# A change to a kernel

A Trainium2 kernel in Tile. Each change is traced through the code before it is run; then its result is given, and at the end why.

## The inputs

From the reference program:

~~~python
D_MODEL = 1024
BATCH = 1
SEQ = 128
DEPTH = 1
DEC_BATCH = 1
DEC_SEQ = 2048
PAST_LEN = 128
GRID_W = 64
D_MIX = D_MODEL
A_W = D_MIX // 4
B_W = D_MIX // 4
B_GROUPS = 4
B_HD = B_W // B_GROUPS
CHUNK = 128
C_W = D_MIX // 2
C_HEADS = 8
C_HD = C_W // C_HEADS
WIN_ROWS = 8
WIN_COLS = 16
Q_BLOCK = WIN_COLS
K_BLOCK = 2 * WIN_COLS
N_COL_BLOCKS = GRID_W // Q_BLOCK
CONV_K = 3
ALPHA = (2 * DEPTH) ** 0.25
BETA = (8 * DEPTH) ** -0.25
ATTN_SCALE = C_HD ** -0.5
NEG_INF = -1e30
_BRANCH_WIDTHS = (A_W, A_W, A_W, A_W, B_W, B_W, B_W, C_W, C_W, C_W, C_W)
IN_W = sum(_BRANCH_WIDTHS)
SPLIT_POINTS = tuple(sum(_BRANCH_WIDTHS[:i + 1]) for i in range(len(_BRANCH_WIDTHS) - 1))
kernel_name = "hybrid_dit_conv_gmlp_natten_step"
_first_inputs = setup_inputs
_narrow_inputs = setup_inputs
~~~

The reference program's inputs, by name, type and shape:

~~~text
x_prompt: float32 [1, 128, 1024]
x_sample: float32 [1, 2048, 1024]
cache_k: float32 [1, 1, 128, 8, 64]
cache_v: float32 [1, 1, 128, 8, 64]
c: float32 [1, 1024]
c_ctx: float32 [1024]
w_ada: float32 [1, 1024, 3072]
b_ada: float32 [1, 3072]
w_in: float32 [1, 1024, 3840]
conv_w: float32 [1, 3, 256]
gmlp_ln_g: float32 [1, 256]
gmlp_ln_b: float32 [1, 256]
w_spatial: float32 [1, 4, 128, 128]
b_spatial: float32 [1, 4, 128]
rpb: float32 [1, 8, 15, 31]
w_out: float32 [1, 1024, 1024]
ln_g: float32 [1, 1024]
ln_b: float32 [1, 1024]
~~~

## The kernel

This version passes the check below. Parts that the changes do not touch are left out, as marked.

~~~python
from contextlib import ExitStack
import numpy as np
import concourse.bass as bass
import concourse.tile as tile
import concourse.bass_isa as bass_isa
from concourse import mybir
from concourse.masks import make_identity
from concourse._compat import with_exitstack
F32 = mybir.dt.float32
F32R = mybir.dt.float32r
F16 = mybir.dt.float16
BF16 = mybir.dt.bfloat16
I32 = mybir.dt.int32
AF = mybir.ActivationFunctionType
ALU = mybir.AluOpType
AX = mybir.AxisListType
PSUM = bass.MemoryType.PSUM
DRAM = bass.MemoryType.DRAM
P = 128
D = 1024
KB = 8
LAT = 2048
CTX = 128
TOK = LAT + CTX
NT = TOK // P
HEADS = 8
ALPHA = 2.0 ** 0.25
EPS = 1e-5
TILES = [(0, 512), (512, 512), (1024, 512), (1536, 512), (2048, 128)]
# ... lines 30 to 35 stand in the diff
RSL = 767
RSP = 1008
RB_ROW0 = [0, 4, 12, 20]
RB_NROW = [11, 15, 15, 12]
COL0 = [0, 8, 24, 32]
UNITS = [(rb, j) for rb in range(4) for j in range(4)]
MASK_OFF = [0, 3 * 352, 3 * (352 + 480)]
MASK_N = 3 * (352 + 480 + 384)
def window_masks():
    import ml_dtypes
    m = np.full((P, MASK_N), -1e30, np.float32)
    for rb, rk in ((0, 0), (1, 1), (3, 2)):
        for j, jk in ((0, 0), (1, 1), (3, 2)):
            for q in range(P):
                r, c = rb * 8 + q // 16, j * 16 + q % 16
                r0 = min(max(r - 4, 0), 24)
                c0 = min(max(c - 8, 0), 48)
# ... lines 53 to 58 left out
def hybrid_step(ctx: ExitStack, tc: tile.TileContext, x_prompt, x_sample, cache_k, cache_v, c, c_ctx,
                w_ada, b_ada, w_in, conv_w, gln_g, gln_b, w_sp, b_sp, rpb, w_out, ln_g, ln_b, masks,
                y_prompt, y_sample, new_k, new_v):
    nc = tc.nc
    V, S, G, PE, SP = nc.vector, nc.scalar, nc.gpsimd, nc.tensor, nc.sync
    def open_pool(name, bufs=1, **kw):
        g = tc.tile_pool(name=name, bufs=bufs, **kw)
        return g, g.__enter__()
    def close_pool(g):
        g.__exit__(None, None, None)
    ctx.enter_context(tc.manual_schedule())
    dram = ctx.enter_context(tc.tile_pool(name="scr", bufs=1, space=DRAM))
    rp_d = dram.tile([HEADS, RP], F32, name="rp_d")
    rs_d = dram.tile([HEADS, P, RSP], F32, name="rs_d")
    v_d = dram.tile([LAT, 4, 256], F16, name="v_d")
    y_d = dram.tile([8, P, TOK], F32, name="y_d")
    g_d = dram.tile([4, D], F32, name="g_d")
    cons = ctx.enter_context(tc.tile_pool(name="cons", bufs=1, side="left"))
    wr = ctx.enter_context(tc.tile_pool(name="wr", bufs=3, side="left"))
    wst = ctx.enter_context(tc.tile_pool(name="wst", bufs=1, side="left"))
    brA = ctx.enter_context(tc.tile_pool(name="brA", bufs=1, side="left"))
    tmpA = ctx.enter_context(tc.tile_pool(name="tmpA", bufs=1, side="left"))
    yst = ctx.enter_context(tc.tile_pool(name="yst", bufs=2, side="left"))
    ident = cons.tile([P, P], F32, name="ident")
    make_identity(nc, ident)
    scal = cons.tile([P, 320], F32, name="scal")
    ncol = [0]
    def col(n=1):
        i = ncol[0]
# ... lines 88 to 95 stand in the diff
        V.tensor_scalar(out=inv, in0=b, scalar1=2.0 ** -14, scalar2=None, op0=ALU.mult)
        V.reciprocal(out=s, in_=inv)
        return s, inv
    def mul(*xs, const=None):
        o = col()
        if len(xs) == 1:
            V.tensor_scalar(out=o, in0=xs[0], scalar1=const, scalar2=None, op0=ALU.mult)
        else:
            V.tensor_scalar(out=o, in0=xs[0], scalar1=xs[1], scalar2=1.0 if const is None else const,
                            op0=ALU.mult, op1=ALU.mult)
        return o
    def all_max(x, n=1):
        o = col(n)
        G.partition_all_reduce(o, x, P, bass_isa.ReduceOp.absmax)
        return o
    def rsqrt(v, y, t):
        V.tensor_scalar(out=t.bitcast(I32), in0=v.bitcast(I32), scalar1=1, scalar2=None,
                        op0=ALU.logical_shift_right)
        V.tensor_scalar(out=y.bitcast(I32), in0=t.bitcast(I32), scalar1=-1, scalar2=0x5F3759DF,
                        op0=ALU.mult, op1=ALU.add)
        for _ in range(3):
            V.tensor_tensor(out=t, in0=y, in1=y, op=ALU.mult)
            V.scalar_tensor_tensor(out=t, in0=t, scalar=-0.5, in1=v, op0=ALU.mult, op1=ALU.mult)
            V.scalar_tensor_tensor(out=y, in0=t, scalar=1.5, in1=y, op0=ALU.add, op1=ALU.mult)
    def w_dma(pool, c0, n, tag):
# ... lines 121 to 133 stand in the diff
            G.tensor_tensor(out=w[:, 1], in0=st, in1=w[:, 0], op=ALU.subtract)
# ... lines 135 to 147 stand in the diff
    def x_load(i):
# ... lines 149 to 171 stand in the diff
    SP.dma_start(out=sc[:, :, 1], in_=c_ctx.rearrange("(k p) -> p k", p=P))
    bt = modp.tile([16, P], F32, name="bt")
    SP.dma_start(out=bt, in_=b_ada[0, 0:2 * D].rearrange("(b p) -> b p", p=P))
    S.activation(out=sct, in_=sc, func=AF.Tanh, scale=0.5)
    V.tensor_scalar(out=sct, in0=sct, scalar1=0.5, scalar2=0.5, op0=ALU.mult, op1=ALU.add)
    V.tensor_tensor(out=sc, in0=sc, in1=sct, op=ALU.mult)
    sc4 = cons.tile([P, KB, 4], F32R, name="sc4")
# ... lines 179 to 240 stand in the diff
    mm = all_max(mm, 2)
    b1, b2 = col(), col()
# ... lines 243 to 274 stand in the diff
            S.activation(out=hf[:, a], in_=tp[:, a], func=AF.Identity, scale=modT[:, 8 + k, m:m + 1],
                         bias=modT[:, k, m:m + 1])
        hv = hf[:, 0:g * n].rearrange("p (g n) -> p g n", g=g)
        hi = h_hi[:, k0:k0 + g, t0:t0 + n]
        V.tensor_copy(hi, hv)
        G.tensor_tensor(out=h_lo[:, k0:k0 + g, t0:t0 + n], in0=hv, in1=hi, op=ALU.subtract)
    side = []
    acc = [0.0]
    period = [1e9]
    def tick(ns):
        if not side:
            return
        acc[0] += ns
        while side and acc[0] >= period[0]:
            acc[0] -= period[0]
            side.pop(0)()
    def flush():
        while side:
            side.pop(0)()
    def proj(ps, w, mov, n):
        for k in range(KB):
            for i, (a, b) in enumerate(((0, h_hi), (0, h_lo), (1, h_hi))):
                PE.matmul(out=ps, lhsT=w[:, a, k, :], rhs=mov(b, k), start=(k == 0 and i == 0),
                          stop=(k == KB - 1 and i == 2))
                tick(n / 2.4)
    def nat(t0, n):
        return lambda b, k: b[:, k, t0:t0 + n]
    def tokproj(ps, w, i):
        for k in range(KB):
            for q, (a, b) in enumerate(((h_hi, 0), (h_hi, 1), (h_lo, 0))):
                PE.matmul(out=ps, lhsT=a[:, k, i * P:(i + 1) * P], rhs=w[:, b, k, :],
                          start=(k == 0 and q == 0), stop=(k == KB - 1 and q == 2))
                tick(256 / 2.4)
    def gate(ps, wd, n, pool, nm):
        th = pool.tile([P, 512], F32, name=nm, tag=nm)
        S.activation(out=th[:, :n], in_=ps, func=AF.Tanh, scale=wd["ch"])
        V.scalar_tensor_tensor(out=th[:, :n], in0=th[:, :n], scalar=1.0, in1=ps, op0=ALU.add, op1=ALU.mult)
        return th
    wV = []
    def dma_wv(p):
        wV.append(w_dma(brA, VV0 + 256 * p, 256, "z"))
    def split_wv(p):
        w_split(wV[p], xp.tile([P, 2, KB, 256], F16, name="wV", tag="wB", bufs=4), False)
        w_scale(wV[p])
    jobs = []
    for hp in range(4):
        jobs += [("q", hp, Q0 + P * hp), ("k", hp, K0 + P * hp), ("gc", hp, GC + P * hp)]
        cb = hp // 2
        if hp % 2 == 0:
            jobs += [("xa", cb, XA + P * cb), ("ca", cb, CA + P * cb)]
        else:
            jobs += [("ba", cb, BA + P * cb), ("ga", cb, GA + P * cb)]
    wj = {}
    def job_dma(n):
        if n < len(jobs):
            wj[n] = w_dma(wst, jobs[n][2], P, "wstage")
    def job_max(n):
        if n < len(jobs):
            w_max(wj[n])
    def job_split(n):
# ... lines 335 to 382 stand in the diff
            for i in range(n // P):
                for g in range(2):
                    PE.matmul(out=sps[64 * g:64 * g + 64, i * P:(i + 1) * P],
                              lhsT=vln[i][:, cb * P + 64 * g:cb * P + 64 * g + 64],
                              rhs=wspT[:, 2 * cb + g, :], start=True, stop=True)
            yb = yst.tile([P, 512], F32, name="yb", tag="yst")
            for i in range(n // P):
                V.tensor_tensor(out=yb[:, i * P:(i + 1) * P], in0=sps[:, i * P:(i + 1) * P], in1=bsb[:, cb, :], op=ALU.add)
            V.scalar_tensor_tensor(out=yb[:, :n], in0=yb[:, :n], scalar=wB["g%d" % cb]["cu"], in1=ug[:, cb, :n],
# ... lines 392 to 443 stand in the diff
            G.tensor_scalar(out=vl, in0=vl, scalar1=mv[:, i, 2:3], scalar2=mv[:, i, 3:4], op0=ALU.mult, op1=ALU.add)
# ... lines 445 to 452 stand in the diff
            proj(ups[:, :n], wug["u"][:, :, :, cb * P:cb * P + P], nat(t0, n), n)
            gps = bps.tile([P, 512], F32, name="gps", tag="pj", bufs=3)
# ... lines 455 to 493 stand in the diff
    def bound(am):
        b = col()
        V.tensor_scalar(out=b, in0=am, scalar1=b2, scalar2=1.02, op0=ALU.mult, op1=ALU.mult)
# ... lines 497 to 503 stand in the diff
        hv = v_ctx[:, 2 * p:2 * p + 2, :]
        cvs = cv_sb[:, 256 * p:256 * p + 256].rearrange("t (a b) -> t a b", a=2)
        S.activation(out=hv[:, :, 0:P], in_=cvs, func=AF.Copy, scale=s_v)
        V.scalar_tensor_tensor(out=hv[:, :, P:256], in0=cvs, scalar=s_v, in1=hv[:, :, 0:P], op0=ALU.mult, op1=ALU.subtract)
    prep_v(0)
    prep_v(1)
    for p in range(2):
        cv = wV[p]["cv"]
        for i in range(NT):
            if p == 0 and i == 1:
                spatial(*pend.pop())
            vps = bps.tile([P, 256], F32, name="vvps", tag="vps")
            tokproj(vps, wV[p]["w"], i)
            if i < NT - 1:
                vt = xp.tile([P, 2, 256], F16, name="vt", bufs=3)
            else:
                vt = v_pr[:, 2 * p:2 * p + 2, :]
            pv2 = vps.rearrange("t (a b) -> t a b", a=2)
            S.activation(out=vt[:, :, 0:P], in_=pv2, func=AF.Copy, scale=cv)
            V.scalar_tensor_tensor(out=vt[:, :, P:256], in0=pv2, scalar=cv, in1=vt[:, :, 0:P], op0=ALU.mult, op1=ALU.subtract)
            if i < NT - 1:
                SP.dma_start(out=v_d[i * P:(i + 1) * P, 2 * p:2 * p + 2, :], in_=vt)
            else:
                nv = xp.tile([P, 256], F32, name="nv", tag="hf", bufs=2)
                S.activation(out=nv, in_=vps, func=AF.Copy, scale=wV[p]["c"])
                SP.dma_start(out=new_v[0, 0, :, 4 * p:4 * p + 4, :].rearrange("t h d -> t (h d)"), in_=nv)
    flush()
    close_pool(pg)
    close_pool(xg)
    ag, ap = open_pool("attn", side="right")
    pg, aps = open_pool("aps", bufs=1, space=PSUM)
    QS = ap.tile([P, 2, TOK], F16, name="QS")
    KH = ap.tile([P, 2, TOK + CTX], F16, name="KH")
    KL = ap.tile([P, 2, TOK + CTX], F16, name="KL")
    VW = ap.tile([P, 8, 4, 256], F16, name="VW")
    sgc = ap.tile([P, TOK], F32, name="sgc")
    TB = ap.tile([P, 4, 608], F32, name="TB")
    PH = ap.tile([P, 3, 2 * 640], F16, name="PH")
    msk = ap.tile([P, MASK_N], BF16, name="msk")
    SP.dma_start(out=msk, in_=masks)
    G.memset(TB, 0.0)
    G.memset(PH, 0.0)
    z = brA.tile([P, 2180], F32, name="z", tag="z")
    G.memset(z, 0.0)
    def zr(t0, n):
        o = 1 if t0 < LAT else 2
        return z[:, t0 + o:t0 + o + n]
    def unit_view(b, k, rb):
        return b[:, k, rb * 512:(rb + 1) * 512].rearrange("p (r j c) -> p j r c", r=8, j=4)
    def qmov(t0, n):
        if t0 < LAT:
            return lambda b, k: unit_view(b, k, t0 // 512)
        return nat(t0, n)
# ... lines 557 to 569 left out
    def scale_raw(sig):
        for h in range(2):
            G.tensor_scalar(out=raws[h], in0=raws[h], scalar1=sig, scalar2=1.0, op0=ALU.mult, op1=ALU.mult)
# ... lines 573 to 575 left out
    def make_tables(u):
# ... lines 577 to 584 left out
        for h in range(2):
            G.tensor_tensor(out=TB[:, tslot(u) + h, P:P + n], in0=raws[h][:, off:off + n],
                            in1=msk[:, mo:mo + n], op=ALU.add)
    class Attn:
# ... lines 589 to 609 left out
        def scores(self, u):
# ... lines 611 to 630 left out
            for h in range(2):
# ... lines 632 to 638 left out
                else:
                    V.tensor_reduce(out=sm[:, 0:1], in_=s, op=ALU.max, axis=AX.X)
                    src = s
                V.tensor_scalar(out=sm[:, 1:2], in0=sm[:, 0:1], scalar1=st_["isig"], scalar2=-1.0, op0=ALU.mult, op1=ALU.mult)
                S.activation(out=pt[:, :P + n], in_=src, func=AF.Exp, bias=sm[:, 1:2], scale=st_["isig"], accum_out=sm[:, 2:3])
                out.append((pt, sm, n))
            self.p[u] = out
        def split(self, u):
            pr = self.p.pop(u)
# ... lines 648 to 652 left out
            for pt, sm, n in pr:
                S.activation(out=pt[:, :P + n], in_=pt[:, :P + n], func=AF.Copy, scale=sm[:, 3:4])
            ts = []
            for pt, sm, n in pr:
# ... lines 657 to 661 left out
                G.tensor_tensor(out=lo, in0=pt[:, :P + n], in1=hi, op=ALU.subtract)
                t = ap.tile([P, 10, P], F16, name="ptr", bufs=4)
                SP.dma_start_transpose(out=t[:, 0:2 * w // P, :], in_=PH[:, b, 0:2 * w])
                ts.append(t)
            self.pt[u] = (ts, w // P, n)
        def values(self, u):
            t, nch, n = self.pt.pop(u)
            hp = self.hp
            o = aps.tile([P, P], F32, name="o", tag="o")
            for ch in range(nch):
                if ch == 0:
                    vt, kk = (v_ctx if u < 16 else v_pr)[:, hp, :], P
                else:
                    rb, j = UNITS[u]
                    vt, kk = VW[:, RB_ROW0[rb] // 4 + ch - 1, j, :], min(P, n - (ch - 1) * P)
                for i, (a, b) in enumerate(((0, 0), (0, 1), (1, 0))):
                    for h in range(2):
                        PE.matmul(out=o[64 * h:64 * h + 64, :], lhsT=vt[0:kk, a * P + 64 * h:a * P + 64 * h + 64],
                                  rhs=t[h][0:kk, b * nch + ch, :], start=(ch == 0 and i == 0),
                                  stop=(ch == nch - 1 and i == 2))
# ... lines 682 to 690 left out
            else:
                ys = yst.tile([P, P], F32, name="yp", tag="yst")
                V.scalar_tensor_tensor(out=ys, in0=o, scalar=st_["cpv"], in1=sgc[:, LAT:TOK], op0=ALU.mult, op1=ALU.mult)
                SP.dma_start(out=y_d[4 + hp, :, LAT:TOK], in_=ys)
    post = {}
    def open_out():
        close_pool(ag)
        post["og"], post["op"] = open_pool("outp", side="right")
        post["wo"] = post["op"].tile([P, 2, KB, D], F32R, name="wo")
        wo_dma(0)
        wo_dma(1)
    def wo_dma(k):
        if k < KB:
            post[k] = post["op"].tile([P, D], F32, name="wos", tag="wos", bufs=2)
            SP.dma_start(out=post[k], in_=w_out[0, k * P:(k + 1) * P, :])
    def wo_split(k):
        st = post.pop(k)
        wo = post["wo"]
        S.activation(out=wo[:, 0, k, :], in_=st, func=AF.Copy)
        V.tensor_tensor(out=wo[:, 1, k, :], in0=st, in1=wo[:, 0, k, :].bitcast(F32), op=ALU.subtract)
        wo_dma(k + 2)
    later = []
    cidx = 0
    while cidx < len(jobs):
        kind, idx, _ = jobs[cidx]
        wd = wj[cidx]
        w = wd["w"]
        if kind == "q":
            if idx == 0:
                load_raw(0)
                gather_v(0)
            s_q, inv_q = pow2(bound(wd["am"]), 1.0)
# ... lines 723 to 729 stand in the diff
            wd["ch"] = mul(wd["c"], const=0.5)
        if kind == "ba":
            wa_ = wj[cidx]
            wg_ = wj[cidx + 1]
            wg_["ch"] = mul(wg_["c"], const=0.5)
            cvts = {}
            def conv(ti):
                if ti >= len(TILES):
                    return
                t0, n = TILES[ti]
                zb = t0 + (0 if t0 < LAT else 1)
                ct = tmpA.tile([P, 512], F32, name="cvt", bufs=2)
                for q in range(3):
                    o = ct if q == 0 else tmpA.tile([P, 512], F32, name="c2")
                    G.tensor_scalar(out=o[:, :n], in0=z[:, zb + q:zb + q + n], scalar1=conv_sb[:, idx, q:q + 1], scalar2=1.0,
                                    op0=ALU.mult, op1=ALU.mult)
                    if q:
                        G.tensor_tensor(out=ct[:, :n], in0=ct[:, :n], in1=o[:, :n], op=ALU.add)
                cvts[ti] = ct
            conv(0)
        for ti, (t0, n) in enumerate(TILES):
            if kind == "ba":
                p1 = aps.tile([P, 512], F32, name="p1", tag="pj", bufs=PJ)
                proj(p1[:, :n], wa_["w"], nat(t0, n), n)
                cvt = cvts.pop(ti)
                conv(ti + 1)
                V.scalar_tensor_tensor(out=cvt[:, :n], in0=p1[:, :n], scalar=wa_["c"], in1=cvt[:, :n], op0=ALU.mult, op1=ALU.mult)
                p2 = aps.tile([P, 512], F32, name="p2", tag="pj", bufs=PJ)
                proj(p2[:, :n], wg_["w"], nat(t0, n), n)
                th = gate(p2[:, :n], wg_, n, tmpA, "th")
                ya = yst.tile([P, 512], F32, name="ya", tag="yst")
                V.scalar_tensor_tensor(out=ya[:, :n], in0=th[:, :n], scalar=wg_["ch"], in1=cvt[:, :n], op0=ALU.mult, op1=ALU.mult)
                SP.dma_start(out=y_d[idx, :, t0:t0 + n], in_=ya[:, :n])
                if ti == 0:
                    job_max(cidx + 2)
                elif ti == 1:
                    job_split(cidx + 2)
                    job_dma(cidx + 3)
                elif ti == 3:
                    job_max(cidx + 3)
                continue
            ps = aps.tile([P, 512], F32, name="pj", tag="pj", bufs=PJ)
            ps = ps[:, :n]
            mov = qmov(t0, n) if kind in ("q", "gc") else nat(t0, n)
            proj(ps, w, mov, n)
            if kind == "q":
                S.activation(out=QS[0:64, 0, t0:t0 + n], in_=ps[0:64], func=AF.Copy, scale=cq[0:64])
                S.activation(out=QS[64:128, 1, t0:t0 + n], in_=ps[64:128], func=AF.Copy, scale=cq[64:128])
                V.scalar_tensor_tensor(out=QS[64:128, 0, t0:t0 + n], in0=ps[0:64], scalar=cq[0:64],
                                       in1=QS[0:64, 0, t0:t0 + n], op0=ALU.mult, op1=ALU.subtract)
                V.scalar_tensor_tensor(out=QS[0:64, 1, t0:t0 + n], in0=ps[64:128], scalar=cq[64:128],
                                       in1=QS[64:128, 1, t0:t0 + n], op0=ALU.mult, op1=ALU.subtract)
            elif kind == "k":
                for h in range(2):
                    a = slice(64 * h, 64 * h + 64)
                    S.activation(out=KH[a, h, t0:t0 + n], in_=ps[a], func=AF.Copy, scale=ckk[a])
                    V.scalar_tensor_tensor(out=KL[a, h, t0:t0 + n], in0=ps[a], scalar=ckk[a], in1=KH[a, h, t0:t0 + n],
                                           op0=ALU.mult, op1=ALU.subtract)
                rng = {1: (0, 1024), 3: (1024, 2048)}.get(ti)
                if ti == 0:
                    cps = aps.tile([P, P], F32, name="cps", tag="o")
                    PE.transpose(cps, ckt, ident)
                    for h in range(2):
                        a = slice(64 * h, 64 * h + 64)
                        S.activation(out=KH[a, h, TOK:], in_=cps[a], func=AF.Copy, scale=s_k[a])
                        V.scalar_tensor_tensor(out=KL[a, h, TOK:], in0=cps[a], scalar=s_k[a], in1=KH[a, h, TOK:],
                                               op0=ALU.mult, op1=ALU.subtract)
                if ti == 4:
                    rng = (2048, TOK + CTX)
                    kp = tmpA.tile([P, P], F32, name="kp", tag="th")
                    S.activation(out=kp, in_=ps, func=AF.Copy, scale=wd["c"])
                    def put_k(kp=kp, idx=idx):
                        kps = aps.tile([P, P], F32, name="kps", tag="o")
                        PE.transpose(kps, kp, ident)
                        kpt = tmpA.tile([P, P], F32, name="kpt", tag="c2")
                        S.activation(out=kpt, in_=kps, func=AF.Copy)
                        SP.dma_start(out=new_k[0, 0, :, 2 * idx:2 * idx + 2, :].rearrange("t h d -> t (h d)"), in_=kpt)
                    later.append(put_k)
# ... lines 808 to 858 left out
    pg, ops = open_pool("ops", bufs=3, space=PSUM)
    gam = o2.tile([P, D], F32, name="gam")
    bet = o2.tile([P, D], F32, name="bet")
    SP.dma_start(out=gam, in_=ln_g[0:1, :].broadcast_to([P, D]))
    SP.dma_start(out=bet, in_=ln_b[0:1, :].broadcast_to([P, D]))
# ... lines 864 to 866 left out
        SP.dma_start(out=g_, in_=g_d[m:m + 1, :].broadcast_to([P, D]))
        g2 = o2.tile([P, D], F32, name="g2", tag="r", bufs=3)
        SP.dma_start(out=g2, in_=g_d[2 + m:3 + m, :].broadcast_to([P, D]))
        G.tensor_tensor(out=g_, in0=g_, in1=g2, op=ALU.add)
# ... lines 871 to 876 left out
        SP.dma_start(out=yf, in_=y_d[:, :, i * P:(i + 1) * P].rearrange("f p t -> p f t"))
        xts[i] = o2.tile([P, D], F32, name="xr", bufs=3)
        SP.dma_start(out=xts[i], in_=src_rows(i))
# ... lines 880 to 885 left out
        S.activation(out=yh[:, 0], in_=yf, func=AF.Copy)
        V.tensor_tensor(out=yh[:, 1], in0=yf, in1=yh[:, 0].bitcast(F32), op=ALU.subtract)
# ... lines 888 to 891 left out
    for i in range(NT):
        out_split(i + 1)
        out_load(i + 2)
        yh, xt = yhs.pop(i), xts.pop(i)
        ps = ops.tile([P, 2, 512], F32, name="ps")
# ... lines 897 to 902 left out
        st = o2.tile([P, 2, 6], F32, name="ost", bufs=2)
# ... lines 904 to 909 left out
        mv = o2.tile([P, 6], F32, name="omv", bufs=2)
        V.bn_aggr(out=mv[:, 0:2], in_=st)
        V.tensor_scalar(out=mv[:, 1:2], in0=mv[:, 1:2], scalar1=EPS, scalar2=None, op0=ALU.add)
        rsqrt(mv[:, 1:2], mv[:, 2:3], mv[:, 3:4])
        V.tensor_scalar(out=mv[:, 4:5], in0=mv[:, 0:1], scalar1=mv[:, 2:3], scalar2=-1.0, op0=ALU.mult, op1=ALU.mult)
        S.activation(out=r, in_=r, func=AF.Identity, scale=mv[:, 2:3], bias=mv[:, 4:5])
        G.tensor_tensor(out=r, in0=r, in1=gam, op=ALU.mult)
        G.tensor_tensor(out=r, in0=r, in1=bet, op=ALU.add)
        dst = y_sample[0, i * P:(i + 1) * P, :] if i < NT - 1 else y_prompt[0]
        SP.dma_start(out=dst, in_=r)
# ... lines 920 to 926 left out
def kernel(**inputs):
# ... lines 928 to 936 left out
    for name, a in vals.items():
        arrays[f"in_{name}_dram"] = a
        args.append(nc.dram_tensor(f"in_{name}_dram", a.shape, _mybir.dt.from_np(a.dtype), kind="ExternalInput").ap())
    for i, (shape, dtype) in enumerate(_OUTS):
        dt = _mybir.dt.from_np(_np.dtype(dtype))
        args.append(nc.dram_tensor(f"out_{i}_dram", shape, dt, kind="ExternalOutput").ap())
# ... lines 943 to 946 left out
~~~

## The check

Each version is built for the chip and then run in the instruction-level simulator with its race detector on. The run must end, and the outputs must be finite and agree with the reference within bounds. A version can fail by a data race, a semaphore race, a deadlock, NaN or inf, wrong values, a read of memory that it has not written, or a refusal by the build. The simulator fills memory that was never written with NaN and refuses most reads of bytes that still belong to an earlier tile. Tile gives a tile its slot at its first write; tiles of one tag take their slots in the order in which the code first writes them, while other ready work may be reordered; a deadlock over slots is found when the kernel is built.

## Change 1, to the kernel above

~~~diff
--- before.py
+++ after.py
@@ -30,6 +30,7 @@
 XA, BA, CA, GA, U0, V0, GB = 0, 256, 512, 768, 1024, 1280, 1536
 Q0, K0, VV0, GC = 1792, 2304, 2816, 3328
 PJ = 3
+WA_BUFS = 14
 PITCH = 32
 RP = 800
 RAWN = 528
@@ -88,8 +89,8 @@
         ncol[0] += n
         assert ncol[0] <= 320
         return scal[:, i:i + n]
-    def pow2(bound, floor):
-        b, inv, s = col(), col(), col()
+    def pow2(bound, floor, n=1):
+        b, inv, s = col(n), col(n), col(n)
         V.tensor_scalar(out=b, in0=bound, scalar1=floor, scalar2=None, op0=ALU.max)
         V.tensor_scalar(out=b.bitcast(I32), in0=b.bitcast(I32), scalar1=0x7F800000, scalar2=None,
                         op0=ALU.bitwise_and)
@@ -121,13 +122,16 @@
         st = pool.tile([P, KB, n], F32, name="wstage", tag=tag)
         SP.dma_start(out=st, in_=w_in[0, :, c0:c0 + n].rearrange("(k p) f -> p k f", p=P))
         return dict(st=st)
-    def w_max(d):
-        am = col()
-        V.tensor_reduce(out=am, in_=d["st"], op=ALU.max, apply_absolute_value=True, axis=AX.XY)
-        d["am"] = all_max(am)
+    def w_max(*ds):
+        am = col(len(ds))
+        for i, d in enumerate(ds):
+            V.tensor_reduce(out=am[:, i:i + 1], in_=d["st"], op=ALU.max, apply_absolute_value=True, axis=AX.XY)
+        am = all_max(am, len(ds))
+        s, inv = pow2(am, 1e-30, len(ds))
+        for i, d in enumerate(ds):
+            d["am"], d["s"], d["inv"] = am[:, i:i + 1], s[:, i:i + 1], inv[:, i:i + 1]
     def w_split(d, w, pool_engine):
-        s, inv = pow2(d["am"], 1e-30)
-        st = d.pop("st")
+        st, s = d.pop("st"), d["s"]
         if pool_engine:
             G.tensor_scalar(out=st, in0=st, scalar1=s, scalar2=1.0, op0=ALU.mult, op1=ALU.mult)
             S.activation(out=w[:, 0], in_=st, func=AF.Copy)
@@ -135,13 +139,13 @@
         else:
             S.activation(out=w[:, 0], in_=st, func=AF.Copy, scale=s)
             V.scalar_tensor_tensor(out=w[:, 1], in0=st, scalar=s, in1=w[:, 0], op0=ALU.mult, op1=ALU.subtract)
-        d["w"], d["inv"] = w, inv
+        d["w"] = w
     def w_scale(d):
         d["c"] = mul(d["inv"], inv_h)
     conv_sb = cons.tile([P, 2, 3], F32, name="conv_sb")
     xg, xp = open_pool("xphase", side="right")
     mg, modp = open_pool("modp", side="left")
-    pg, mps = open_pool("mps", space=PSUM)
+    pg, bps = open_pool("bps", bufs=2, space=PSUM)
     def src_rows(i):
         return x_sample[0, i * P:(i + 1) * P, :] if i < NT - 1 else x_prompt[0]
     xn_t = {}
@@ -149,23 +153,17 @@
         xt = xp.tile([P, D], F32, name="xt", bufs=8)
         SP.dma_start(out=xt, in_=src_rows(i))
         xn_t[i] = xt
-    mvs = {}
-    def x_stats(i, b, nb):
-        if b == 0:
-            mvs["x"] = xp.tile([P, 4, 4], F32, name="mv", bufs=2)
-        mv = mvs["x"]
+    def x_stats(i, mv):
         st = xp.tile([P, 2, 6], F32, name="bst", bufs=2)
         for q in range(2):
             V.bn_stats(out=st[:, q, :], in_=xn_t[i][:, q * 512:(q + 1) * 512])
-        V.bn_aggr(out=mv[:, b, 0:2], in_=st)
-    def x_norm(i0, nb):
-        mv = mvs["x"][:, 0:nb]
+        V.bn_aggr(out=mv[:, 0:2], in_=st)
+    def ln_chain(mv):
         V.tensor_scalar(out=mv[:, :, 1], in0=mv[:, :, 1], scalar1=EPS, scalar2=None, op0=ALU.add)
         rsqrt(mv[:, :, 1], mv[:, :, 2], mv[:, :, 3])
         V.scalar_tensor_tensor(out=mv[:, :, 3], in0=mv[:, :, 0], scalar=-1.0, in1=mv[:, :, 2], op0=ALU.mult, op1=ALU.mult)
-        for b in range(nb):
-            x_ = xn_t[i0 + b]
-            S.activation(out=x_, in_=x_, func=AF.Identity, scale=mv[:, b, 2:3], bias=mv[:, b, 3:4])
+    def x_norm(i, mv):
+        S.activation(out=xn_t[i], in_=xn_t[i], func=AF.Identity, scale=mv[:, 2:3], bias=mv[:, 3:4])
     sc = modp.tile([P, KB, 2], F32, name="sc")
     sct = modp.tile([P, KB, 2], F32, name="sct")
     SP.dma_start(out=sc[:, :, 0], in_=c[0].rearrange("(k p) -> p k", p=P))
@@ -179,62 +177,74 @@
     S.activation(out=sc4[:, :, 0:2], in_=sc, func=AF.Copy)
     V.tensor_tensor(out=sc4[:, :, 2:4], in0=sc, in1=sc4[:, :, 0:2].bitcast(F32), op=ALU.subtract)
     wB = {}
-    modT_ps = mps.tile([P, 16, 4], F32, name="modT_ps")
-    bT_ps = mps.tile([P, 16], F32, name="bT_ps")
-    PE.transpose(bT_ps, bt, ident[0:16, 0:16])
-    bT = modp.tile([P, 16, 1], F32, name="bT")
-    V.tensor_copy(bT[:, :, 0], bT_ps)
-    V.tensor_scalar(out=bT[:, 8:16, :], in0=bT[:, 8:16, :], scalar1=1.0, scalar2=None, op0=ALU.add)
+    UG = {"u0": U0, "g0": GB, "u1": U0 + P, "g1": GB + P}
+    was = {}
+    def ada_dma(part, k):
+        was[part, k] = modp.tile([P, D], F32, name="wa", bufs=WA_BUFS)
+        SP.dma_start(out=was[part, k], in_=w_ada[0, k * P:(k + 1) * P, part * D:(part + 1) * D])
+    for k in range(KB):
+        ada_dma(0, k)
+        if k == 0:
+            x_load(NT - 1)
+    wB["v"] = w_dma(brA, V0, 256, "z")
+    x_load(0)
+    for k in range(KB):
+        ada_dma(1, k)
+    for nm in ("u0", "g0"):
+        wB[nm] = w_dma(wr, UG[nm], P, "wring")
+    x_load(1)
+    wB["u1"] = w_dma(wr, UG["u1"], P, "wring")
+    wB["g1"] = w_dma(wst, UG["g1"], P, "wstage")
+    wsp = xp.tile([P, 4, P], F32, name="wsp", tag="hf", bufs=2)
+    SP.dma_start(out=wsp, in_=w_sp[0].rearrange("g p q -> p g q"))
+    gln = xp.tile([P, 256], F32, name="gln")
+    bln = xp.tile([P, 256], F32, name="bln")
+    SP.dma_start(out=gln, in_=gln_g[0:1, :].broadcast_to([P, 256]))
+    SP.dma_start(out=bln, in_=gln_b[0:1, :].broadcast_to([P, 256]))
+    bsb = xp.tile([P, 2, P], F32, name="bsb")
+    for g in range(4):
+        SP.dma_start(out=bsb[64 * (g % 2):64 * (g % 2) + 64, g // 2, :],
+                     in_=b_sp[0, g:g + 1, :].broadcast_to([64, P]))
+    for i in range(2, 7):
+        x_load(i)
+    modT_ps = bps.tile([P, 3, 16], F32, name="modT_ps", tag="vps")
+    PE.transpose(modT_ps[:, 2, :], bt, ident[0:16, 0:16])
+    bT = modp.tile([P, 16], F32, name="bT")
+    V.tensor_copy(bT, modT_ps[:, 2, :])
+    V.tensor_scalar(out=bT[:, 8:16], in0=bT[:, 8:16], scalar1=1.0, scalar2=None, op0=ALU.add)
     modT = cons.tile([P, 16, 2], F32, name="modT")
-    m4T = modp.tile([P, 16, 4], F32, name="m4T")
-    def ada_block(part, k, pool, eng, bufs, tag, htag, hbufs):
-        wa = pool.tile([P, D], F32, name="wa", tag=tag, bufs=bufs)
-        SP.dma_start(out=wa, in_=w_ada[0, k * P:(k + 1) * P, part * D:(part + 1) * D])
-        wh = pool.tile([P, D], F32R, name="wah", tag=htag, bufs=hbufs)
-        wl = pool.tile([P, D], F32R, name="wal", tag=htag, bufs=hbufs)
-        S.activation(out=wh, in_=wa, func=AF.Copy)
-        eng.tensor_tensor(out=wl, in0=wa, in1=wh.bitcast(F32), op=ALU.subtract)
-        return wh, wl
-    def ada_mm(ps, ws, k):
-        for g in range(2):
-            for q in range(2):
-                PE.matmul(out=ps[:, g, :], lhsT=sc4[:, k, :], rhs=ws[q][:, g * 512:(g + 1) * 512],
-                          start=(k == 0 and q == 0), stop=(k == KB - 1 and q == 1))
-    x_load(NT - 1)
-    UG = {"u0": U0, "g0": GB, "u1": U0 + P, "g1": GB + P}
+    mvp = modp.tile([P, 2, 4], F32, name="mvp")
+    tp16 = []
     for part in range(2):
-        m4ps = mps.tile([4, 2, 512], F32, name="m4ps", bufs=2)
+        ps = [bps.tile([P, 512], F32, name="m4ps", tag=t, bufs=b) for t, b in ((("pj", 3), ("pj", 3)), (("pj", 3), ("sps", 1)))[part]]
         for k in range(KB):
-            ws = ada_block(part, k, modp, V if k % 2 else G, 4, "wa", "wah", 8)
-            ada_mm(m4ps, ws, k)
-            if part == 0 and k == 2:
-                x_stats(NT - 1, 0, 1)
-                x_norm(NT - 1, 1)
-            if part == 1:
-                if k == 0:
-                    wB["v"] = w_dma(brA, V0, 256, "z")
-                elif k == 3:
-                    w_max(wB["v"])
-                elif k == 5:
-                    w_split(wB["v"], xp.tile([P, 2, KB, 256], F16, name="wB", bufs=4), False)
-                elif k == 6:
-                    x_load(0)
-                    x_load(1)
-                elif k == 7:
-                    for nm in ("u0", "g0", "u1"):
-                        wB[nm] = w_dma(wr, UG[nm], P, "wring")
-                    wB["g1"] = w_dma(wst, UG["g1"], P, "wstage")
-                    x_load(2)
-                    x_load(3)
-        m4 = modp.tile([4, 2, 512], F32, name="m4", bufs=2)
-        S.activation(out=m4[:, 0], in_=m4ps[:, 0], func=AF.Copy)
-        V.tensor_copy(m4[:, 1], m4ps[:, 1])
+            for g in range(2):
+                PE.matmul(out=ps[g][0:2, :], lhsT=sc[:, k, :], rhs=was[part, k][:, g * 512:(g + 1) * 512],
+                          start=(k == 0), stop=(k == KB - 1))
+            if (part, k) == (0, 2):
+                x_stats(NT - 1, mvp[:, 0])
+                ln_chain(mvp[:, 0:1])
+                x_norm(NT - 1, mvp[:, 0])
+            if (part, k) == (1, 0):
+                w_max(wB["v"])
+                w_split(wB["v"], xp.tile([P, 2, KB, 256], F16, name="wB", bufs=4), False)
+            if (part, k) == (1, 4):
+                x_stats(0, mvp[:, 1])
+                ln_chain(mvp[:, 1:2])
+                x_norm(0, mvp[:, 1])
+                for h in range(2):
+                    tp = bps.tile([P, 512], F32, name="tp", tag="tp")
+                    for j in range(4):
+                        PE.transpose(tp[:, j * P:(j + 1) * P], xn_t[NT - 1][:, (4 * h + j) * P:(4 * h + j + 1) * P], ident)
+                    tp16.append(tp)
+        m4 = modp.tile([2, 2, 512], F32, name="m4", bufs=2)
+        S.activation(out=m4[:, 0], in_=ps[0][0:2, :], func=AF.Copy)
+        V.tensor_copy(m4[:, 1], ps[1][0:2, :])
+        mT = modT_ps[:, part, :].rearrange("p (b m) -> p b m", m=2)
         for b in range(8):
-            PE.transpose(modT_ps[:, 8 * part + b, :], m4[:, b // 4, (b % 4) * P:(b % 4) * P + P], ident[0:4, 0:4])
+            PE.transpose(mT[:, b, :], m4[:, b // 4, (b % 4) * P:(b % 4) * P + P], ident[0:2, 0:2])
         sl = slice(8 * part, 8 * part + 8)
-        V.tensor_copy(m4T[:, sl], modT_ps[:, sl])
-        V.tensor_tensor(out=modT[:, sl], in0=m4T[:, sl, 0:2], in1=m4T[:, sl, 2:4], op=ALU.add)
-        V.tensor_tensor(out=modT[:, sl], in0=modT[:, sl], in1=bT[:, sl].to_broadcast([P, 8, 2]), op=ALU.add)
+        V.tensor_tensor(out=modT[:, sl], in0=mT, in1=bT[:, sl].rearrange("p (b o) -> p b o", o=1).to_broadcast([P, 8, 2]), op=ALU.add)
     mm = col(2)
     V.tensor_reduce(out=mm[:, 0:1], in_=modT[:, 0:8, :], op=ALU.max, apply_absolute_value=True, axis=AX.XY)
     V.tensor_reduce(out=mm[:, 1:2], in_=modT[:, 8:16, :], op=ALU.max, apply_absolute_value=True, axis=AX.XY)
@@ -243,32 +253,21 @@
     V.scalar_tensor_tensor(out=b1, in0=mm[:, 1:2], scalar=32.0, in1=mm[:, 0:1], op0=ALU.mult, op1=ALU.add)
     s_h, inv_h = pow2(b1, 1e-20)
     V.tensor_scalar(out=modT, in0=modT, scalar1=s_h, scalar2=None, op0=ALU.mult)
-    V.tensor_tensor(out=b2, in0=mm[:, 1:2], in1=mm[:, 0:1], op=ALU.add)
-    V.tensor_scalar(out=b2, in0=b2, scalar1=1024.0, scalar2=None, op0=ALU.mult)
-    close_pool(pg)
     close_pool(mg)
     hg, hp_ = open_pool("hp", side="left")
     h_hi = hp_.tile([P, KB, TOK], F16, name="h_hi")
     h_lo = hp_.tile([P, KB, TOK], F16, name="h_lo")
-    gln = xp.tile([P, 256], F32, name="gln")
-    bln = xp.tile([P, 256], F32, name="bln")
-    SP.dma_start(out=gln, in_=gln_g[0:1, :].broadcast_to([P, 256]))
-    SP.dma_start(out=bln, in_=gln_b[0:1, :].broadcast_to([P, 256]))
-    bsb = xp.tile([P, 2, P], F32, name="bsb")
-    for g in range(4):
-        SP.dma_start(out=bsb[64 * (g % 2):64 * (g % 2) + 64, g // 2, :],
-                     in_=b_sp[0, g:g + 1, :].broadcast_to([64, P]))
-    wsp = xp.tile([P, 4, P], F32, name="wsp", tag="hf", bufs=2)
-    SP.dma_start(out=wsp, in_=w_sp[0].rearrange("g p q -> p g q"))
-    wspT = xp.tile([P, 4, P], F32, name="wspT")
-    pg, bps = open_pool("bps", bufs=2, space=PSUM)
-    def make_h(t0, n, k0, g):
-        m = 0 if t0 < LAT else 1
+    def transposed(t0, n, k0, g):
         tp = bps.tile([P, 512], F32, name="tp", tag="tp")
         for k in range(k0, k0 + g):
             for i in range(n // P):
                 o = (k - k0) * n + i * P
                 PE.transpose(tp[:, o:o + P], xn_t[t0 // P + i][:, k * P:(k + 1) * P], ident)
+        return tp
+    def make_h(t0, n, k0, g, tp=None):
+        m = 0 if t0 < LAT else 1
+        if tp is None:
+            tp = transposed(t0, n, k0, g)
         hf = xp.tile([P, 512], F32, name="hf", bufs=2)
         for k in range(k0, k0 + g):
             a = slice((k - k0) * n, (k - k0 + 1) * n)
@@ -335,48 +334,49 @@
         if n < len(jobs):
             w_split(wj[n], wr.tile([P, 2, KB, P], F16, name="wring"), True)
             w_scale(wj[n])
-    SP.dma_start(out=conv_sb[:, 0, :], in_=conv_w[0, :, 0:P].rearrange("t p -> p t"))
-    SP.dma_start(out=conv_sb[:, 1, :], in_=conv_w[0, :, P:2 * P].rearrange("t p -> p t"))
-    rp_sb = xp.tile([HEADS, RP], F32, name="rp_sb", tag="ug", bufs=2)
-    G.memset(rp_sb, 0.0)
-    SP.dma_start(out=rp_sb[:, 144:144 + 480].rearrange("h (r c) -> h r c", c=PITCH)[:, :, 0:31], in_=rpb[0])
-    SP.dma_start(out=rp_d, in_=rp_sb)
     def skew_bias(h):
         SP.dma_start(out=bass.AP(tensor=rs_d.tensor, offset=rs_d.offset + h * P * RSP,
                                  ap=[[16 * RSP + 32, 8], [RSP + 1, 16], [1, RSL]]),
                      in_=bass.AP(tensor=rp_d.tensor, offset=rp_d.offset + h * RP, ap=[[0, 8], [0, 16], [1, RSL]]))
-    wst_ps = bps.tile([P, 4, P], F32, name="wst_ps", tag="tp")
-    for g in range(4):
-        PE.transpose(wst_ps[:, g, :], wsp[:, g, :], ident)
-    S.activation(out=wspT, in_=wst_ps, func=AF.Copy)
+    for j in range(2):
+        make_h(LAT, P, 4 * j, 4, tp16[j])
+    w_scale(wB["v"])
+    V.tensor_tensor(out=b2, in0=mm[:, 1:2], in1=mm[:, 0:1], op=ALU.add)
+    V.tensor_scalar(out=b2, in0=b2, scalar1=1024.0, scalar2=None, op0=ALU.mult)
+    BT = [(LAT, 128), (0, 128), (128, 128), (256, 256), (512, 512), (1024, 512), (1536, 512)]
+    wug = {"u": xp.tile([P, 2, KB, 256], F16, name="wB", bufs=4), "g": xp.tile([P, 2, KB, 256], F16, name="wB", bufs=4)}
+    def prep_ug(cb):
+        u, g = wB["u%d" % cb], wB["g%d" % cb]
+        w_max(u, g)
+        w_split(u, wug["u"][:, :, :, cb * P:cb * P + P], False)
+        w_split(g, wug["g"][:, :, :, cb * P:cb * P + P], False)
+        w_scale(u)
+        w_scale(g)
+        g["ch"] = mul(g["c"], const=0.5)
+        g["cu"] = mul(g["ch"], u["c"])
+    wspT = xp.tile([P, 4, P], F32, name="wspT")
     cv_sb = xp.tile([P, 512], F32, name="cv_sb")
-    SP.dma_start(out=cv_sb, in_=cache_v[0, 0].rearrange("t h d -> t (h d)"))
-    ck_sb = xp.tile([P, 512], F32, name="ck_sb", tag="hf", bufs=2)
-    SP.dma_start(out=ck_sb, in_=cache_k[0, 0].rearrange("t h d -> t (h d)"))
     ckm = col(2)
-    V.tensor_reduce(out=ckm[:, 0:1], in_=ck_sb, op=ALU.max, apply_absolute_value=True, axis=AX.X)
-    V.tensor_reduce(out=ckm[:, 1:2], in_=cv_sb, op=ALU.max, apply_absolute_value=True, axis=AX.X)
-    ckm = all_max(ckm, 2)
-    BT = [(LAT, 128), (0, 128), (128, 128), (256, 256), (512, 512), (1024, 512), (1536, 512)]
-    for k in range(0, KB, 4):
-        make_h(LAT, P, k, 4)
-    w_scale(wB["v"])
-    wug = {"u": xp.tile([P, 2, KB, 256], F16, name="wB", bufs=4), "g": xp.tile([P, 2, KB, 256], F16, name="wB", bufs=4)}
-    def prep_ug(nm):
-        w_max(wB[nm])
-        cb = int(nm[1])
-        w_split(wB[nm], wug[nm[0]][:, :, :, cb * P:cb * P + P], False)
-        w_scale(wB[nm])
-        if nm[0] == "g":
-            wB[nm]["ch"] = mul(wB[nm]["c"], const=0.5)
-            wB[nm]["cu"] = mul(wB[nm]["ch"], wB["u%d" % cb]["c"])
-    prep_ug("u0")
-    prep_ug("g0")
-    x_stats(0, 0, 2)
-    x_stats(1, 1, 2)
-    x_norm(0, 2)
-    prep_ug("u1")
-    prep_ug("g1")
+    def prep_consts():
+        wst_ps = bps.tile([P, 4, P], F32, name="wst_ps", tag="tp")
+        for g in range(4):
+            PE.transpose(wst_ps[:, g, :], wsp[:, g, :], ident)
+        S.activation(out=wspT, in_=wst_ps, func=AF.Copy)
+    def load_cache():
+        SP.dma_start(out=conv_sb[:, 0, :], in_=conv_w[0, :, 0:P].rearrange("t p -> p t"))
+        SP.dma_start(out=conv_sb[:, 1, :], in_=conv_w[0, :, P:2 * P].rearrange("t p -> p t"))
+        SP.dma_start(out=cv_sb, in_=cache_v[0, 0].rearrange("t h d -> t (h d)"))
+        ck_sb = tmpA.tile([P, 512], F32, name="ck_sb", tag="cvt", bufs=2)
+        SP.dma_start(out=ck_sb, in_=cache_k[0, 0].rearrange("t h d -> t (h d)"))
+        rp_sb = xp.tile([HEADS, RP], F32, name="rp_sb", tag="ug", bufs=2)
+        G.memset(rp_sb, 0.0)
+        SP.dma_start(out=rp_sb[:, 144:144 + 480].rearrange("h (r c) -> h r c", c=PITCH)[:, :, 0:31], in_=rpb[0])
+        SP.dma_start(out=rp_d, in_=rp_sb)
+        return ck_sb
+    def cache_max(ck_sb):
+        V.tensor_reduce(out=ckm[:, 0:1], in_=ck_sb, op=ALU.max, apply_absolute_value=True, axis=AX.X)
+        V.tensor_reduce(out=ckm[:, 1:2], in_=cv_sb, op=ALU.max, apply_absolute_value=True, axis=AX.X)
+    prep_ug(0)
     def spatial(t0, n, vln, ug):
         for cb in range(2):
             sps = bps.tile([P, 512], F32, name="sps", tag="sps", bufs=1)
@@ -392,52 +392,53 @@
                                    op0=ALU.mult, op1=ALU.mult)
             SP.dma_start(out=y_d[2 + cb, :, t0:t0 + n], in_=yb[:, :n])
     pend = []
+    nxt = {1: mvp[:, 1:2]}
     for ti, (t0, n) in enumerate(BT):
+        nb = n // P
+        xs = [(BT[ti + 2][0] + i * P) // P for i in range(BT[ti + 2][1] // P)] if ti + 2 < len(BT) else []
+        for i in {1: range(7, 8), 3: range(8, 12), 4: range(12, 16)}.get(ti, ()):
+            x_load(i)
+        if ti == 2:
+            ck_sb = load_cache()
+        if ti == 3:
+            side.append(lambda: cache_max(ck_sb))
+            dma_wv(0)
+        if ti == 4:
+            side.append(lambda: w_max(wV[0]))
+            side.append(lambda: split_wv(0))
+            side.append(lambda: dma_wv(1))
+        if ti == 5:
+            job_dma(0)
+            side.append(lambda: w_max(wV[1]))
+            side.append(lambda: split_wv(1))
         if ti + 1 < len(BT):
             n0, nn = BT[ti + 1]
-            i0, nb = n0 // P, nn // P
-            if ti == 1:
-                for i in range(2):
-                    x_stats(2 + i, i, 2)
-                x_norm(2, 2)
-            if ti == 3:
-                dma_wv(0)
-            if ti == 4:
-                side.append(lambda: w_max(wV[0]))
-                side.append(lambda: split_wv(0))
-                side.append(lambda: dma_wv(1))
-            if ti == 5:
-                job_dma(0)
-            for i in {0: range(4, 8), 3: range(8, 12), 4: range(12, 16)}.get(ti, ()):
-                x_load(i)
-            if ti > 1:
-                for i in range(nb):
-                    side.append(lambda i=i, i0=i0, nb=nb: x_stats(i0 + i, i, nb))
-                side.append(lambda i0=i0, nb=nb: x_norm(i0, nb))
             gk = 512 // nn
             for k in range(0, KB, gk):
                 side.append(lambda k=k, n0=n0, nn=nn, gk=gk: make_h(n0, nn, k, gk))
-            acc[0] = 0.0
-            period[0] = (24 * (n // P) * 107 + 96 * n / 2.4) / (len(side) + 1.0)
-        else:
-            side.append(lambda: w_max(wV[1]))
-            side.append(lambda: split_wv(1))
-            acc[0] = 0.0
-            period[0] = 11000.0
-        nb = n // P
-        mv = xp.tile([P, 4, 4], F32, name="mv2", bufs=2)
+        mv = xp.tile([P, 8, 4], F32, name="mv", bufs=2)
+        for j, i in enumerate(xs):
+            side.append(lambda i=i, mv=mv, j=nb + j: x_norm(i, mv[:, j]))
+        if ti + 1 < len(BT):
+            est = 24 * nb * 107 + 96 * n / 2.4
+            period[0] = max(700.0, (est - 3500.0) / len(side))
+            acc[0] = 0.5 * period[0]
         vraw = xp.tile([P, 4, 256], F32, name="vraw", bufs=2)
-        for i in range(nb):
-            vps = bps.tile([P, 256], F32, name="vps", tag="vps")
-            tokproj(vps, wB["v"]["w"], t0 // P + i)
-            S.activation(out=vraw[:, i], in_=vps, func=AF.Copy, scale=wB["v"]["c"])
-            st = xp.tile([P, 6], F32, name="bst2", bufs=2)
-            V.bn_stats(out=st, in_=vraw[:, i])
-            V.bn_aggr(out=mv[:, i, 0:2], in_=st)
-        mb = mv[:, 0:nb]
-        V.tensor_scalar(out=mb[:, :, 1], in0=mb[:, :, 1], scalar1=EPS, scalar2=None, op0=ALU.add)
-        rsqrt(mb[:, :, 1], mb[:, :, 2], mb[:, :, 3])
-        V.scalar_tensor_tensor(out=mb[:, :, 3], in0=mb[:, :, 0], scalar=-1.0, in1=mb[:, :, 2], op0=ALU.mult, op1=ALU.mult)
+        for i in range(max(nb, len(xs))):
+            if i < nb:
+                vps = bps.tile([P, 256], F32, name="vps", tag="vps")
+                tokproj(vps, wB["v"]["w"], t0 // P + i)
+                S.activation(out=vraw[:, i], in_=vps, func=AF.Copy, scale=wB["v"]["c"])
+                if ti == 0:
+                    prep_ug(1)
+                    prep_consts()
+            if i < len(xs):
+                x_stats(xs[i], mv[:, nb + i])
+            if i < nb:
+                st = xp.tile([P, 6], F32, name="bst2", bufs=2)
+                V.bn_stats(out=st, in_=vraw[:, i])
+                V.bn_aggr(out=mv[:, i, 0:2], in_=st)
+        ln_chain(mv[:, 0:nb + len(xs)])
         vln = []
         for i in range(nb):
             vl = vraw[:, i]
@@ -445,8 +446,6 @@
             G.tensor_tensor(out=vl, in0=vl, in1=gln, op=ALU.mult)
             G.tensor_tensor(out=vl, in0=vl, in1=bln, op=ALU.add)
             vln.append(vl)
-        if pend:
-            spatial(*pend.pop())
         ug = xp.tile([P, 2, 512], F32, name="ug", bufs=2)
         for cb in range(2):
             ups = bps.tile([P, 512], F32, name="ups", tag="pj", bufs=3)
@@ -455,39 +454,53 @@
             proj(gps[:, :n], wug["g"][:, :, :, cb * P:cb * P + P], nat(t0, n), n)
             th = gate(gps[:, :n], wB["g%d" % cb], n, tmpA, "th")
             V.tensor_tensor(out=ug[:, cb, :n], in0=ups[:, :n], in1=th[:, :n], op=ALU.mult)
+            if cb == 0 and pend:
+                spatial(*pend.pop())
         pend.append((t0, n, vln, ug))
         flush()
-    gps4 = [bps.tile([4, 1, 512], F32, name="gp%d" % g, tag="tp") for g in range(2)]
+    gps4 = [bps.tile([4, 512], F32, name="gp%d" % g, tag="tp") for g in range(2)]
     gws = {}
+    def gate_dma(k):
+        if k < KB:
+            gws[k] = xp.tile([P, D], F32, name="wa", tag="xt", bufs=8)
+            SP.dma_start(out=gws[k], in_=w_ada[0, k * P:(k + 1) * P, 2 * D:3 * D])
     def gate_block(k):
-        if k < KB:
-            gws[k] = ada_block(2, k, xp, V, 8, "xt", "xt", 8)
         if k > 0:
             ws = gws.pop(k - 1)
             for g in range(2):
                 for q in range(2):
-                    PE.matmul(out=gps4[g][:, 0, :], lhsT=sc4[:, k - 1, :], rhs=ws[q][:, g * 512:(g + 1) * 512],
+                    PE.matmul(out=gps4[g], lhsT=sc4[:, k - 1, :], rhs=ws[q][:, g * 512:(g + 1) * 512],
                               start=(k == 1 and q == 0), stop=(k == KB and q == 1))
+        if k < KB:
+            wh = xp.tile([P, D], F32R, name="wah", tag="xt", bufs=8)
+            wl = xp.tile([P, D], F32R, name="wal", tag="xt", bufs=8)
+            S.activation(out=wh, in_=gws[k], func=AF.Copy)
+            V.tensor_tensor(out=wl, in0=gws[k], in1=wh.bitcast(F32), op=ALU.subtract)
+            gws[k] = wh, wl
+        gate_dma(k + 2)
     def gate_end():
         gba = xp.tile([4, D], F32, name="gba", tag="xt", bufs=8)
         G.memset(gba, 0.0)
         SP.dma_start(out=gba[0:2], in_=b_ada[0:1, 2 * D:3 * D].broadcast_to([2, D]))
         for g in range(2):
-            V.tensor_tensor(out=gba[:, g * 512:(g + 1) * 512], in0=gps4[g][:, 0, :], in1=gba[:, g * 512:(g + 1) * 512], op=ALU.add)
+            V.tensor_tensor(out=gba[:, g * 512:(g + 1) * 512], in0=gps4[g], in1=gba[:, g * 512:(g + 1) * 512], op=ALU.add)
         SP.dma_start(out=g_d, in_=gba)
+    gate_dma(0)
+    gate_dma(1)
     for k in range(KB + 1):
         side.append(lambda k=k: gate_block(k))
     side.append(gate_end)
-    for h in range(HEADS):
-        side.append(lambda h=h: skew_bias(h))
     side.append(lambda: job_max(0))
     side.append(lambda: job_split(0))
     side.append(lambda: job_dma(1))
+    for h in range(HEADS):
+        side.append(lambda h=h: skew_bias(h))
     side.append(lambda: job_max(1))
     side.append(lambda: job_split(1))
     side.append(lambda: job_dma(2))
     acc[0] = 0.0
     period[0] = 3000.0
+    cam = all_max(ckm, 2)
     v_ctx = cons.tile([P, 4, 256], F16, name="v_ctx")
     v_pr = cons.tile([P, 4, 256], F16, name="v_pr")
     inv_v = []
@@ -497,7 +510,7 @@
         return b
     def prep_v(p):
         b = bound(wV[p]["am"])
-        V.tensor_tensor(out=b, in0=b, in1=ckm[:, 1:2], op=ALU.max)
+        V.tensor_tensor(out=b, in0=b, in1=cam[:, 1:2], op=ALU.max)
         s_v, iv = pow2(b, 1.0)
         inv_v.append(iv)
         wV[p]["cv"] = mul(wV[p]["c"], s_v)
@@ -723,7 +736,7 @@
             cq = mul(wd["c"], s_q)
         elif kind == "k":
             b = bound(wd["am"])
-            V.tensor_tensor(out=b, in0=b, in1=ckm[:, 0:1], op=ALU.max)
+            V.tensor_tensor(out=b, in0=b, in1=cam[:, 0:1], op=ALU.max)
             s_k, inv_k = pow2(b, 1.0)
             ckk = mul(wd["c"], s_k)
         elif kind == "gc":
~~~

### Trace

1. Hunks in order.
 - `WA_BUFS = 14` is added.
 - `pow2` takes a width `n` and allocates columns of `scal`.
 - `w_max` takes several weights and now runs `pow2`; `w_split` reads `d["s"]`.
 - PSUM pool `mps` goes; `bps` opens early, with tags `vps`, `pj`, `sps`, `tp`.
 - `x_stats`, `ln_chain` and `x_norm` take `mv` explicitly.
 - The ada phase issues 16 `wa` loads up front (tag `wa`, 14 slots) and multiplies in F32; `modT_ps` sits in `vps`, `m4ps` in `pj`/`sps`, and `tp16` is made early.
 - `make_h` may take a ready `tp`; constant loads move; `load_cache`, `cache_max` and paired `prep_ug` appear.
 - In the `BT` loop `w_max(wV[1])` and `split_wv(1)` move from the last trip to `ti == 5`; statistics run two tiles ahead; `spatial` moves into the `cb` loop.
 - `gate_block` gets a prefetch; `ckm` after reduction becomes `cam`.

2. Column budget. Old per weight: `am` 1, `all_max` 1, `pow2` 3, total 5. New for `len(ds)` weights: 1+1+3 per weight. The total for `assert ncol[0] <= 320` is unchanged. `d["inv"]` is now written in `w_max`, before every `w_scale`; each printed split has its `w_max` ahead of it. This closes.

3. PSUM. `vps` 2, `pj` 3, `sps` 1, `tp` 2 make 8 banks, the full PSUM. Part 0 takes two `pj`; part 1 takes `pj` and `sps`. `tp16` holds both `tp` slots from (1, 4) until `make_h(LAT, P, 4 * j, 4, tp16[j])`, and the next `tp` user comes after that. The `modT_ps` additions have one PSUM input (`mT`) and one SBUF input (`bT`), which is legal. Each `m4ps` accumulation has its own bank, started once at k=0. Closed.

4. Values of `modT`. `sc[:, k, :]` is [128, 2] F32 and `was` is F32, so the hi/lo sum is no longer needed. `mT` views 16 columns as (b, m), matching the transposes of `m4` [2, 128] pieces. `bT[:, 8:16]` carries the +1 for part 1. Closed.

5. `wa` slots. Loads (0,0)..(1,5) fill 14 slots; (1,6) needs one released. The readers of (0,0) are matmuls written later in the code. Could SP wait for ever? The matmul at (0,0) needs `sc` and `was[0, 0]`, both loaded ahead of the stalled DMA, and nothing queued behind it on SP. With each engine following its own written order, PE reads (0,0) and (0,1), and both late loads proceed. `x_load(NT - 1)`, read at (0,2), was issued after k=0. No cycle between engines is shown.

6. Does a tick run `x_norm` before `ln_chain` has written its scale? `tokproj` ticks 24 × 106.67 = 2560 per token tile.
 - ti=0: 3 side items, period 4188/3 = 1396, acc 698. 3258 gives 2 pops, both `make_h`; `x_norm` is third.
 - ti=1: 4 items, period 1047, acc 523.5. 3083.5 is below 3141, so 2 pops, both `make_h`.
 - ti=2: 8 items, period 700, acc 350. 2910 gives 4 pops, all `make_h`.
 - ti=3: 13 items, period 913.5. 5577 gives 6 pops; 9 items precede `x_norm`.
 - ti=4: 15 items, period 1816.8. 11148 gives 6 pops; 11 precede.
 Every `x_norm` is emitted after `ln_chain`. Closed, narrowly at ti=0, 1 and 2.

7. `xt` slots (8): tiles 16, 0..6 fill them. Tile 7 at ti=1 takes 16's slot. Tiles 8..11 at ti=3 take those of 0..3, last read by `make_h` in trips 0, 1 and 2. Tiles 12..15 take 4..7. Each normalisation comes one trip ahead of its `make_h`. `mv` needs at most 4+4 = 8 rows, as allocated.

8. `ug` slots (2): `ug0`, `ug1`, then `rp_sb` at ti=2 after `spatial` has consumed `ug0` at ti=1. `ug2` then needs `rp_sb`'s slot, whose last reader is the DMA to `rp_d`, already written. Slots come from a free pool, so this closes. `vraw` holds at most two live tiles.

9. `wB` slots. The tag has `bufs=4` in `xp`. First writes in order: the `v` weight (1), `wug["u"]` (2), `wug["g"]` (3), `split_wv(0)` at ti=4 (4), `split_wv(1)` (5). The fifth needs a release. The old code put it in the last trip with `period[0] = 11000.0`; `tokproj` there ticks 4 × 2560 = 10240, so `w_max` popped after the final read of the `v` weight and the split later still. The fifth then had the `v` slot.

10. New code: `if ti == 5:` appends `w_max(wV[1])` and `split_wv(1)` ahead of eight `make_h(1536, ...)` items. Est is 30752, 10 items, period 2725, acc 1363. Popping starts at tick sum 1362; `split_wv(1)` pops at 4087, inside the second `tokproj` of ti=5. Who still needs the four slots?
 - `v`: `tokproj(vps, wB["v"]["w"], t0 // P + i)` for i = 12..15 at ti=6.
 - `u`, `g`: `proj(ups...)` and `proj(gps...)` at ti=5 and ti=6.
 - `wV[0]["w"]`: the whole `for p in range(2)` loop later.
 None can be released before ti=6's reads.

11. Can those reads happen? The first write of the new tile is `S.activation(out=w[:, 0], in_=st, func=AF.Copy, scale=s)`. Behind it on ScalarE stand the `vraw` evacuations of `vps` for ti=5 and the `hf` activations of `make_h(1536, ...)`. The PE needs `vps` slots (2) to continue ti=5 and needs `h_hi` for tokens 1536.. before its ti=6 reads. The Trainium skill says ScalarE is strict FIFO. So ScalarE waits for a `wB` slot, the slot waits for PE at ti=6, and PE waits for ScalarE work behind the blocked activation. This is a cycle, not a delay.

12. Could other ready work go first? The kernel enters `tc.manual_schedule()`, and its `side`/`tick` mechanism places the side items by hand, which points to engine streams kept as written. If instructions of ScalarE and the other engines were freely moved past the blocked ones, the cycle would open; no printed line gives that freedom. This remains the doubt.

13. Remaining places. `gate_block` keeps two prefetched inputs plus wh/wl pairs inside 8 `xt` slots. `brA` tag `z`: `dma_wv(1)` follows `split_wv(0)`. `modp` holds 14 × 4096 + 2 × 4096 bytes plus small tiles, under the about 69.6 KB that `hp` needs in the same place. `cam` is formed after `cache_max` was flushed at ti=3.

14. Weighing. Arithmetic, PSUM and tick order hold. The fault met first is the fifth `wB` tile, requested one trip before any slot can be released, with the releasing reads dependent on later ScalarE work. The `wa` overcommit could block only under a stricter global order, with the same kind of result. The forecast is a deadlock over slots, found at build.

Verdict before the run: it deadlocks (chance of passing: 17 in 100).

### Result

The version deadlocked.

~~~text
DeadlockException: Deadlock detected!
Tile wV_1748 (needed by I-1749, InstActivation from kernel.py::140) is waiting for a slot of tag 'wB' of pool 'xphase' (bufs=4); all of that tag's slots are held by wB_244, wB_333, wB_334, wV_1361.
Tile vps_1803 (needed by I-1804, InstMatmult from kernel.py::304) is waiting for a slot of tag 'vps' (without tag= or offset=, a tile's tag is its name) of pool 'bps' (bufs=2); all of that tag's slots are held by vps_1732, vps_1765.
If the tiles on a line above must be live at the same time, raise bufs= for their tag or give some of them another tag.
  line 956, in kernel: with _tile.TileContext(nc) as tc:
~~~

## Trying a fix

Steps 9 to 11 found this fault: wV_1748 is the tile of `split_wv(1)`, the fifth of tag 'wB' (bufs=4), while wB_244, wB_333, wB_334 and wV_1361 hold the slots; vps_1803 waits behind vps_1732 and vps_1765. The split must follow the last `tokproj` read of the `v` weight.

~~~diff
--- before.py
+++ after.py
@@ -411,5 +411,4 @@
             job_dma(0)
             side.append(lambda: w_max(wV[1]))
-            side.append(lambda: split_wv(1))
         if ti + 1 < len(BT):
             n0, nn = BT[ti + 1]
@@ -424,4 +423,8 @@
             period[0] = max(700.0, (est - 3500.0) / len(side))
             acc[0] = 0.5 * period[0]
+        else:
+            side.append(lambda: split_wv(1))
+            acc[0] = 0.0
+            period[0] = 11000.0
         vraw = xp.tile([P, 4, 256], F32, name="vraw", bufs=2)
         for i in range(max(nb, len(xs))):
~~~

At ti=6 the four `tokproj` calls tick 10240, below 11000, so the split is written inside the first `proj`, after the final read of the `v` weight, and takes that slot. `w_max(wV[1])` stays at ti=5, where it needs no 'wB' slot; nine items then give a period of 3028. The other queues and slot counts recount cleanly. The remaining risk is a second fault, in left-out lines or in values, that the build stop hid. Chance of passing: 85 in 100.

The patched version passed the check.

The run confirms that the patched order builds and gives right values; it was not run on a chip. The patch cures the fault for the check, because the last reads of the `v` weight no longer wait on work behind the split. It gives up the earlier place of `split_wv(1)`, but keeps `w_max(wV[1])` at `ti == 5`. The two hunks ran together, so neither is proven alone. The try's "must follow the last `tokproj` read" is stricter than the rule: it is enough that none of the remaining reads of the `v` weight depends on the split, be it through data, through slots or through the written order of any engine, PE included.

## Why change 1 failed

The rule is in the message (slots of a tag) and in the code (`manual_schedule`, with `tick` fixing the place): a first write waiting for a slot holds back the later ScalarE work that PE needs to reach the releasing reads. The kernel before the change was protected by queuing the split only in the last trip, with period 11000 above the 10240 ticks of its `tokproj` calls.

On a chip. The build stops while the instructions are being ordered, so no program exists and nothing reaches a chip.

The trace in hindsight. Steps 9 to 11 decided it.

Step 10 is false in "the whole `for p in range(2)` loop later": `wV[0]["w"]` is read only while p is 0.

Step 11 is false in "the `vraw` evacuations of `vps` for ti=5" standing behind the activation. The evacuation for i = 0 is ahead of it; only the later three are behind. PE therefore stops inside ti=5, at the fourth `vps` tile, before `h_hi` for 1536 matters.

Step 12 left open whether ScalarE work could pass the blocked activation; the result settles that it did not. Step 14's doubt over the `wa` slots is settled by the patched version, which passed with those 14 slots unchanged.

To carry over. When a change moves a first write of a tile of a full tag earlier under a manual schedule, list the holders of the slots and their last reads. Then check that at least one holder can be released, that is, that none of its remaining reads depends on the new write, or on work placed behind it, or behind an instruction that waits for it, on the same engine.
